# A change to a kernel

A Trainium2 kernel in Tile. Each change is traced through the code before it is run; then its result is given, and at the end why.

## The inputs

From the reference program:

~~~python
D_MODEL = 1024
BATCH = 1
SEQ = 256
DEPTH = 1
DEC_BATCH = 8
DEC_SEQ = 4
PAST_LEN = 1024
PAGE_SIZE = 128
D_PLE = 256
A_GROUPS = 4
A_WIDTH = 128
A_CHUNK = 128
A_DIM = A_GROUPS * A_WIDTH
B_HEADS = 8
B_HEAD_DIM = 64
B_DIM = B_HEADS * B_HEAD_DIM
MOBA_BLOCK = 256
MOBA_TOPK = 3
Q_BLOCK = 64
D_FF = 4 * D_MODEL
IN_DIM = 2 * A_DIM + 3 * B_DIM
EPS = 1e-6
kernel_name = "hymba_gmlp_moba_decode_step"
_drawn_inputs = setup_inputs
def setup_inputs(seed: int = 0) -> dict:
    key = jax.random.key(seed)
    ks = jax.random.split(key, 24)
    n_pages = PAST_LEN // PAGE_SIZE
    n_used = DEC_BATCH * n_pages
    n_pool = n_used + (n_used + 3) // 4
    f32 = jnp.float32
    nrm = lambda k, shp, sc: jax.random.normal(k, shp, f32) * sc
    gain = lambda k, shp: 1.0 + 0.05 * jax.random.normal(k, shp, f32)
    page_table = jax.random.permutation(ks[6], n_pool)[:n_used].reshape(DEC_BATCH, n_pages).astype(jnp.int32)
    return {
        "x_prompt": nrm(ks[0], (BATCH, SEQ, D_MODEL), 1.0),
        "x_sample": nrm(ks[1], (DEC_BATCH, DEC_SEQ, D_MODEL), 1.0),
        "p_prompt": nrm(ks[2], (DEPTH, BATCH, SEQ, D_PLE), 1.0),
        "p_sample": nrm(ks[3], (DEPTH, DEC_BATCH, DEC_SEQ, D_PLE), 1.0),
        "cache_k": nrm(ks[4], (DEPTH, n_pool, PAGE_SIZE, B_HEADS, B_HEAD_DIM), 1.0),
        "cache_v": nrm(ks[5], (DEPTH, n_pool, PAGE_SIZE, B_HEADS, B_HEAD_DIM), 1.0),
        "page_table": page_table,
        "ln1": gain(ks[7], (DEPTH, D_MODEL)),
        "w_in": nrm(ks[8], (DEPTH, D_MODEL, IN_DIM), D_MODEL ** -0.5),
        "a_v_norm": gain(ks[9], (DEPTH, A_GROUPS, A_WIDTH)),
        "a_ws": nrm(ks[10], (DEPTH, A_GROUPS, A_CHUNK, A_CHUNK), A_CHUNK ** -0.5),
        "a_bs": gain(ks[11], (DEPTH, A_GROUPS, A_CHUNK)),
        "q_norm": gain(ks[12], (DEPTH, B_HEAD_DIM)),
        "k_norm": gain(ks[13], (DEPTH, B_HEAD_DIM)),
        "w_out": nrm(ks[14], (DEPTH, A_DIM + B_DIM, D_MODEL), (A_DIM + B_DIM) ** -0.5),
        "ln2": gain(ks[15], (DEPTH, D_MODEL)),
        "w_up": nrm(ks[16], (DEPTH, D_MODEL, D_FF), D_MODEL ** -0.5),
        "w_down": nrm(ks[17], (DEPTH, D_FF, D_MODEL), D_FF ** -0.5),
        "ln3": gain(ks[18], (DEPTH, D_MODEL)),
        "w_ple_gate": nrm(ks[19], (DEPTH, D_MODEL, D_MODEL), D_MODEL ** -0.5),
        "w_ple_proj": nrm(ks[20], (DEPTH, D_PLE, D_MODEL), D_PLE ** -0.5),
        "ple_norm": gain(ks[21], (DEPTH, D_MODEL)),
    }
def setup_inputs(seed=0):
    import zlib
    import numpy as np
    out = dict(_drawn_inputs(seed))
    spreads = {}
    factors = {'a_bs': 2.705, 'q_norm': 8.0, 'ln3': 8.0, 'ple_norm': 3.587}
    for name, (base, spread) in spreads.items():
        noise = np.random.default_rng([zlib.crc32(name.encode()), seed]).standard_normal(out[name].shape)
        drawn = base * np.exp(spread * noise) if base else spread * noise
        out[name] = __import__('jax').numpy.asarray(drawn.astype(out[name].dtype))
    for name, factor in factors.items():
        out[name] = (out[name] * factor).astype(out[name].dtype)
    return out
~~~

## The kernel

This version passes the check below. Lines that stand in the diff are not repeated here, as marked.

~~~python
from contextlib import ExitStack
import concourse.bass as bass
import concourse.tile as tile
from concourse import mybir
from concourse._compat import with_exitstack
F32 = mybir.dt.float32
F32R = mybir.dt.float32r
I32 = mybir.dt.int32
AF = mybir.ActivationFunctionType
OP = mybir.AluOpType
AX = mybir.AxisListType
N = 288
NP = 256
NS = 32
D = 1024
EPS = 1e-6
SCALE = 0.125
NEG = -1e30
NRAW = 4
NHI = 3
# ... lines 21 to 38 stand in the diff
                     y_o, k_o, vp_o, vs_o, s_o):
    nc = tc.nc
    pe, act, dve, pool, sp = nc.tensor, nc.scalar, nc.vector, nc.gpsimd, nc.sync
    sb = ctx.enter_context(tc.tile_pool(name="sb", bufs=1))
    ps = ctx.enter_context(tc.tile_pool(name="ps", bufs=1, space=bass.MemoryType.PSUM))
    uid = [0]
    def stile(shape, tag, bufs=1, dt=F32):
        uid[0] += 1
        return sb.tile(shape, dt, name=f"{tag}_{uid[0]}", tag=tag, bufs=bufs)
    def ptile(tag, bufs):
        uid[0] += 1
        return ps.tile([128, 512], F32, name=f"{tag}_{uid[0]}", tag=tag, bufs=bufs)
    def mm_ps():
        return ptile("mm", 3)
    def misc_ps():
        return ptile("misc", 3)
    def s_ps():
        return ptile("S", 2)
    def tmp():
# ... lines 58 to 70 stand in the diff
    first = stile([128, 1], "first")
    act.activation(first, eps, AF.Abs_reciprocal_sqrt)
    heps = stile([128, 1], "heps")
    dve.memset(heps, -0.5 * EPS)
    ln1 = lambda k: vec_sb[:, k:k + 1]
    ln2 = lambda k: vec_sb[:, 8 + k:9 + k]
    ln3 = lambda k: vec_sb[:, 16 + k:17 + k]
    plen = lambda k: vec_sb[:, 24 + k:25 + k]
    avn = lambda k: vec_sb[:, 32 + k:33 + k]
# ... lines 80 to 161 stand in the diff
        due(1)
        if unit is not None:
# ... lines 164 to 184 stand in the diff
    def split(dh, dl, src, scale=None):
        if scale is None:
            act.activation(dh, src, AF.Copy)
            dve.tensor_tensor(dl, src, dh.bitcast(F32), OP.subtract)
        else:
            act.activation(dh, src, AF.Copy, scale=scale)
# ... lines 191 to 197 stand in the diff
        act.activation(y, ss, AF.Abs_reciprocal_sqrt, bias=eps, scale=1.0 / count)
        act.activation(v, ss, AF.Identity, bias=heps, scale=-0.5 / count)
        act.activation(y2, y, AF.Square)
        return y, v, y2
    def rsqrt_dve(r, y, v, y2):
        dve.tensor_tensor(v, v, y2, OP.mult)
        dve.scalar_tensor_tensor(r, v, 1.5, y, OP.add, OP.mult)
    def g_rstd(name, acc):
        t = rsqrt_act(stat(acc, ones), D)
        yield 0
        st[name] = stile([128, N], "rs", 2)
        rsqrt_dve(st[name], *t)
    st = {}
    def k8(c, A, B, p=None):
        p = mm_ps() if p is None else p
        for k in range(8):
# ... lines 214 to 219 stand in the diff
    load_w(0, 2)
    load_x(act, 1, 2)
    load_x(act, 2, 4)
    load_x(act, 4, 6)
    load_w(1, 2)
    load_w(2, 2)
# ... lines 226 to 231 stand in the diff
    xacc = tmp()
    warm = misc_ps()
    for _ in range(NWARM):
        pe.matmul(warm[:, 0:128], lhsT=ones, rhs=ones, start=True, stop=True)
    qp = [s_ps(), s_ps(), mm_ps(), mm_ps()]
    for c in range(4):
        for i in range(2):
            k = 2 * c + i
            split(Ah[:, k], Al[:, k], h[:, k], ln1(k))
            split_hi(c, 512 * i, 512 * i + 512)
            split_lo(c, 512 * i, 512 * i + 512)
            for j in range(4):
                s = slice(512 * i + 128 * j, 512 * i + 128 * j + 128)
# ... lines 245 to 251 stand in the diff
    for _ in g_rstd("r1", xacc):
        pass
    def load_p():
        t = stile([128, 4 * N], "T5")
        p_sb = t[:, :2 * N].rearrange("p (k n) -> p k n", k=2)
        act.dma_start(p_sb, pT)
        t = stile([128, 4 * N], "T6").bitcast(F32R)
        st["p"] = [t[:, 2 * N * i:2 * N * i + 2 * N].rearrange("p (k n) -> p k n", k=2) for i in range(2)]
        split(*st["p"], p_sb)
    def u_ple(c, i):
        ph, pl = st["p"]
        ps = []
        for j in range(4):
            p = mm_ps() if j % 2 else misc_ps()
            ps.append(p)
            for k in range(2):
                s = slice(512 * k + 128 * j, 512 * k + 128 * j + 128)
                mm3(p[:, :N], hi[c][:, s], lo[c][:, s], ph[:, k], pl[:, k], k == 0, k == 1)
# ... lines 270 to 286 stand in the diff
        rsqrt_dve(r, *t)
        for m in range(8):
            yield 1
            dve.scalar_tensor_tensor(e[:, m], e[:, m], plen(m), r, OP.mult, OP.mult)
    def in_tile(c, name, tag):
        j = c % 4
        if j == 0:
            st[name] = stile([128, 4, N], tag)
        return j, st[name][:, j]
    def u_qk(c, name, tag, g):
        p = qp[c][:, :N] if c < 4 else k8(c, Ah, Al)
        yield 1
        j, dst = in_tile(c, name, tag)
# ... lines 300 to 311 stand in the diff
                src = dst[pp, NP:N].rearrange("p (b q) -> p b q", b=8)
                if hh:
                    act.activation(Qb[pp, j, :, :, 2 * j + hh], src, AF.Copy)
                else:
                    dve.tensor_copy(Qb[pp, j, :, :, 2 * j + hh], src)
# ... lines 317 to 324 stand in the diff
    vn_s = stile([NS, 512], "vns")
    def u_v(c):
        p = k8(c, Ah, Al)
# ... lines 328 to 349 stand in the diff
                r = tmp()
                rsqrt_dve(r, *ts[j % 2])
                dst = st["a"][:, j]
# ... lines 353 to 375 stand in the diff
        pe.matmul(p[:, NP:N], lhsT=an[0:NS, 256:384], rhs=abd_sb[:, g, :], start=True, stop=True)
        yield 1
        Mh, Ml = mix()
        t = tmp()
        dve.tensor_tensor(t[:, :NP].rearrange("p (c t) -> p c t", c=2), p[:, :NP].rearrange("p (c t) -> p c t", c=2),
                          abs_sb[:, g:g + 1, :].to_broadcast([128, 2, 128]), OP.add)
        dve.tensor_tensor(t[:, NP:].rearrange("p (b t) -> p b t", b=8), p[:, NP:N].rearrange("p (b t) -> p b t", b=8),
                          abs_sb[:, g:g + 1, 0:4].to_broadcast([128, 8, 4]), OP.add)
        dve.tensor_tensor(t, t, st["u"][:, g], OP.mult)
# ... lines 385 to 448 stand in the diff
            st[f"S{n // 2}"] = s_ps()
        S = st[f"S{n // 2}"]
        c0 = 256 * (n % 2)
        for j in range(4):
            for b in range(4):
                q0 = 256 * j + 128 * g + 32 * b
# ... lines 455 to 466 stand in the diff
            st["bm"] = stile([128, 5], "bm", 2)
            st["ow"] = stile([128, NS], "ow", 2)
        bs, bm, ow = st["bs"], st["bm"], st["ow"]
        dve.tensor_reduce(bs[:, n:n + 1], S[:, c0:c0 + 256], AX.X, OP.add)
        dve.tensor_reduce(bm[:, n:n + 1], S[:, c0:c0 + 256], AX.X, OP.max)
        if n < 3:
            return
        S0, S1 = st["S0"], st["S1"]
        dve.tensor_tensor(ow, po[:, 0:NS], omask[:, 32 * g:32 * g + 32], OP.add)
        dve.tensor_reduce(bm[:, 4:5], ow, AX.X, OP.max)
        P = stile([128, 4 * N], "T4" if g else "T5")
        s1 = stile([128, 8], "s1", 2)
        w4 = stile([128, 4], "w4", 2)
        b5 = stile([128, 5], "b5", 2)
        dve.tensor_reduce(s1[:, 0:1], bs, AX.X, OP.min)
        dve.scalar_tensor_tensor(w4, bs, s1[:, 0:1], iota, OP.is_le, OP.mult)
        dve.tensor_reduce(s1[:, 1:2], w4, AX.X, OP.max)
        dve.tensor_scalar(b5[:, 0:4], w4, s1[:, 1:2], NEG, op0=OP.is_equal, op1=OP.mult)
        dve.memset(b5[:, 4:5], 0.0)
        dve.tensor_tensor(bm, bm, b5, OP.add)
        dve.tensor_reduce(s1[:, 2:3], bm, AX.X, OP.max)
        dve.tensor_scalar(b5, b5, s1[:, 2:3], SCALE, op0=OP.subtract, op1=OP.mult)
        sm = stile([128, 5], "sm", 2)
        for n in range(4):
            act.activation(P[:, 256 * n:256 * n + 256], (S0, S1)[n // 2][:, 256 * (n % 2):256 * (n % 2) + 256],
                           AF.Exp, bias=b5[:, n:n + 1], scale=SCALE, accum_out=sm[:, n:n + 1])
        act.activation(P[:, 1024:1056], ow, AF.Exp, bias=b5[:, 4:5], scale=SCALE, accum_out=sm[:, 4:5])
        yield 0
        rs = stile([128, 1], "rsum", 2)
# ... lines 496 to 517 stand in the diff
            for b in range(4):
                pe.matmul(st["O"][32 * b:32 * b + 32, :], lhsT=PT[0:NS, 1024 + 32 * b:1056 + 32 * b], rhs=vn_s,
                          start=True, stop=False, tile_position=(0, 32 * b))
        O = st["O"]
        for j in range(2):
            for b in range(4):
                c = 128 * (2 * n + j) + 32 * b
# ... lines 525 to 546 stand in the diff
            p = mm_ps()
            P.append(p)
            for k in range(4):
                s = slice(256 * k + 128 * jj, 256 * k + 128 * jj + 128)
                mm3(p[:, :N], hi[c][:, s], lo[c][:, s], Mh[:, 4 * half + k], Ml[:, 4 * half + k], k == 0, k == 3)
        yield 1
        for jj in range(2):
            m = 2 * i + jj
            dve.tensor_tensor(h[:, m], h[:, m], P[jj][:, :N], OP.add)
            if half:
                if jj == 0:
                    st[f"L{i}"] = stile([128, 4 * N], f"T{i + 1}")
                t = st[f"L{i}"].bitcast(F32R).rearrange("p (k s n) -> p k s n", k=2, s=2)
                residual(m, t[:, jj, 0], t[:, jj, 1], ln2(m))
    def residual(m, dh, dl, g):
        split(dh, dl, h[:, m], g)
        if m == 0:
            st["acc"] = stile([128, N], "acc", 1)
            act.activation(st["acc"], h[:, m], AF.Square)
        else:
# ... lines 567 to 575 stand in the diff
        dve.tensor_tensor(aws_sb, aws_sb, tri[:, None, :].to_broadcast([128, 4, 128]), OP.mult)
        dve.tensor_tensor(abd_sb, abd_sb, tri[0:NS, None, 0:NS].to_broadcast([NS, 4, NS]), OP.mult)
    in_units = (
        lambda c: u_qk(c, "q", "T2", qng), lambda c: u_qk(c, "k", "T3", kng), u_v, u_u, u_a,
    )
    def u_w(c):
        if c < 20:
            return in_units[c // 4](c)
        if PLE <= c < PLE + 2:
            return u_ple(c, c - PLE)
        half, i = divmod(c - 20 - 2 * (c > PLE), 4)
        return u_out(c, half, i)
    for c in range(4):
        resume(u_w(c))
    wn, kn, cnt = 4, 0, {"G": 0, "A": 0}
    for op in ORDER:
        if op == "w":
# ... lines 593 to 606 stand in the diff
            load_p()
        elif op == "s":
            tc.keep_in_program_order(sp.dma_start(s_o, st["a"][:, :, NP:N]))
        elif op == "S":
            for o, t in ((k_o, st["k"]), (vp_o, vn_p), (vs_o, vn_s)):
                tc.keep_in_program_order(sp.dma_start(o, t))
    hid = []
    for s in range(4):
        t = stile([128, 4096], "kv", NKV)
        hid += [t[:, 2 * N * i:2 * N * i + 2 * N] for i in range(7)]
    for nm in ("T5", "T6"):
        t = stile([128, 4 * N], nm)
        hid += [t[:, 2 * N * i:2 * N * i + 2 * N] for i in range(2)]
    hid = [t.bitcast(F32R).rearrange("p (s n) -> p s n", s=2) for t in hid]
    class Parts:
        def __init__(self, s):
            self.s = s
        def __getitem__(self, ix):
            k = ix[1]
            return st[f"L{k // 2}"].bitcast(F32R).rearrange("p (k s n) -> p k s n", k=2, s=2)[:, k % 2, self.s]
    def u_up(c, m):
        if m == 1:
            yield from ()
        p = k8(c, Parts(0), Parts(1))
        yield 2 if m == 0 else 1
        t, r = tmp(), tmp()
        dve.tensor_tensor(t, p, st["r2"], OP.mult)
        dve.scalar_tensor_tensor(r, t, 0.0, t, OP.max, OP.mult)
# ... lines 635 to 642 stand in the diff
            st["dp"] = mm_ps()
        p = st["dp"]
        for k in range(8):
            s = slice(128 * k, 128 * k + 128)
            x = hid[8 * kg + k]
            mm3(p[:, :N], hi[c][:, s], lo[c][:, s], x[:, 0], x[:, 1], kg == 0 and k == 0, kg == 3 and k == 7)
        if kg < 3:
            return
        yield 1
        dve.tensor_tensor(h[:, m], h[:, m], p[:, :N], OP.add)
        residual(m, Gh[:, m], Gl[:, m], ln3(m))
    def u_gate(c, m):
        p = k8(c, Gh, Gl)
        yield 2 if m == 0 else 1
        t = tmp()
        for n in (slice(0, N),) if m < 7 else (slice(0, N // 2), slice(N // 2, N)):
# ... lines 659 to 670 stand in the diff
        wn += 1
    Gh = stile([128, 8, N], "Ah", dt=F32R)
    Gl = stile([128, 8, N], "Al", dt=F32R)
    for m in range(8):
        for kg in range(4):
            step(u_dn(wn, m, kg), wn)
# ... lines 677 to 702 stand in the diff
           ln2, w_up, w_down, ln3, w_ple_gate, w_ple_proj, ple_norm):
    import numpy as np
    import concourse.bacc as _bacc
    from concourse.bass_utils import run_bass_kernel_spmd as _run
    A = lambda a: np.asarray(a)
    x = np.concatenate([A(x_prompt).reshape(NP, D), A(x_sample).reshape(NS, D)])
    p = np.concatenate([A(p_prompt).reshape(NP, 256), A(p_sample).reshape(NS, 256)])
    feat = lambda a: a.T.reshape(-1, 128, N).transpose(1, 0, 2)
    def chunks(m, kt, nf):
        a = A(m)
        a = a.reshape(a.shape[0] // (128 * kt), kt, 128, a.shape[1] // nf, nf)
        return a.transpose(3, 0, 2, 1, 4).reshape(-1, 128, 1024)
    wi = A(w_in)[0]
    cols = [wi[:, s:s + 512] for s in (1024, 1536, 2048, 0, 512)]
    wo = A(w_out)[0]
    head = np.concatenate([chunks(cols[0], 2, 512)] + [chunks(c, 8, 128) for c in cols[1:]] + [chunks(wo[:512], 4, 256), chunks(wo[512:], 4, 256)])
    wall = np.concatenate(
        [head[:PLE], chunks(A(w_ple_proj)[0], 2, 512), head[PLE:], chunks(A(w_up)[0], 8, 128),
         chunks(A(w_down)[0], 8, 128), chunks(A(w_ple_gate)[0], 8, 128)])
    kc = A(cache_k)[0].reshape(NPOOL, 128, 4, 2, 64).transpose(0, 3, 4, 2, 1).reshape(NPOOL, 128, 512)
    vc = A(cache_v)[0].reshape(NPOOL, 128, 512)
    c8 = lambda a: A(a).reshape(-1, 128).T
    vec = np.concatenate([c8(ln1), c8(ln2), c8(ln3), c8(ple_norm), A(a_v_norm)[0].T,
                          np.tile(A(q_norm)[0], 2)[:, None], np.tile(A(k_norm)[0], 2)[:, None]], axis=1)
    ws = A(a_ws)[0]
    aws = ws.transpose(2, 0, 1)
    abd = np.zeros((8, 4, 4, 8, 4), np.float32)
    for b in range(8):
        abd[b, :, :, b, :] = ws[:, :4, :4].transpose(2, 0, 1)
    ins = {
        "w": wall, "xT": feat(x), "pT": feat(p), "kT": kc, "vP": vc,
        "pt": A(page_table).reshape(1, 64), "vec": vec, "const": _constants(),
        "aws": aws, "abd": abd.reshape(NS, 4, NS), "abs": A(a_bs)[0],
    }
    ins = {k: np.ascontiguousarray(v) for k, v in ins.items()}
    outs = {"y_o": (128, 8, N), "k_o": (128, 4, N), "vp_o": (128, 2, 512), "vs_o": (NS, 512), "s_o": (128, 4, NS)}
    nc = _bacc.Bacc("TRN2", target_bir_lowering=False, num_devices=1)
    args = [nc.dram_tensor(k, v.shape, mybir.dt.from_np(v.dtype), kind="ExternalInput").ap() for k, v in ins.items()]
    args += [nc.dram_tensor(k, s, F32, kind="ExternalOutput").ap() for k, s in outs.items()]
    with tile.TileContext(nc) as tc:
        tile_decode_step(tc, *args)
    r = _run(nc, [ins], core_ids=[0]).results[0]
    tok = lambda a: np.ascontiguousarray(np.asarray(a).transpose(2, 1, 0).reshape(a.shape[2], -1))
    y, k, s = (tok(r[n]) for n in ("y_o", "k_o", "s_o"))
    vp = np.ascontiguousarray(np.asarray(r["vp_o"]).transpose(1, 0, 2))
    return (y[:NP].reshape(1, NP, D), y[NP:].reshape(8, 4, D),
            k[:NP].reshape(1, 1, NP, 8, 64), vp.reshape(1, 1, NP, 8, 64),
            k[NP:].reshape(1, 8, 4, 8, 64), np.asarray(r["vs_o"]).reshape(1, 8, 4, 8, 64),
            s.reshape(1, 8, 4, 4, 128))
~~~

## The check

Each version is built for the chip and then run in the instruction-level simulator with its race detector on. The run must end, and the outputs must be finite and agree with the reference within bounds. A version can fail by a data race, a semaphore race, a deadlock, NaN or inf, wrong values, a read of memory that it has not written, or a refusal by the build. The simulator fills memory that was never written with NaN and refuses most reads of bytes that still belong to an earlier tile. Tile gives a tile its slot at its first write; tiles of one tag take their slots in the order in which the code first writes them, while other ready work may be reordered; a deadlock over slots is found when the kernel is built.

## Change 1, to the kernel above

~~~diff
--- before.py
+++ after.py
@@ -21,18 +21,10 @@
 NKV = 4
 NTMP = 7
 PLE = 24
-NWARM = 9
-W_HOLD = 24
-PAGE_HOLD = 126
-LEAD = 2
+NWARM = 10
 NPOOL = 80
-QUEUES_START = "ssssssss"
-N_START = 2
-QUEUES = "ssspspsp"
-QUEUES_END = "sapppspa"
 ORDER = (
-    "w w w m T T T w w w w w w w w T w w - w w w T - T G G s T G A G T w T T T A A - A - T w - "
-    "T T w w T T P w S w w w w w"
+    "w w m T w w T w w T w w T w w w T w w T w w T A w T S A T A T G G T G G T A w w T w T w T T s P w w w w w w"
 ).split()
 @with_exitstack
 def tile_decode_step(ctx: ExitStack, tc: tile.TileContext, w, xT, pT, kT, vP, pt, vec, const, aws, abd, abs_,
@@ -58,13 +50,14 @@
         return stile([128, N], "tmp", NTMP)
     pt_sb = stile([1, 64], "pt", dt=I32)
     vec_sb = stile([128, 38], "vec")
-    cst = stile([128, 604], "const")
+    cst = stile([128, 732], "const")
     aws_sb = stile([128, 4, 128], "aws")
     abd_sb = stile([NS, 4, NS], "abd")
     abs_sb = stile([128, 4, 128], "abs")
     ones = stile([128, 128], "ones")
     eps = stile([128, 1], "eps")
     pool.dma_start(pt_sb, pt)
+    dve.tensor_scalar(pt_sb, pt_sb, NPOOL - 1, 0, op0=OP.min, op1=OP.max)
     sp.dma_start(vec_sb, vec)
     dve.memset(ones, 1.0)
     dve.memset(eps, EPS)
@@ -80,82 +73,85 @@
     qng = vec_sb[:, 36:37]
     kng = vec_sb[:, 37:38]
     ident = cst[:, 0:128]
-    cmask = cst[:, 128:256]
-    blk = cst[:, 256:384]
-    omask = cst[:, 384:448]
-    hmask = cst[:, 448:456]
-    sel = cst[:, 456:472]
-    iota = cst[:, 472:476]
-    tri = cst[:, 476:604]
+    cmask = cst[:, 128:384]
+    blk = cst[:, 384:512]
+    omask = cst[:, 512:576]
+    hmask = cst[:, 576:584]
+    sel = cst[:, 584:600]
+    iota = cst[:, 600:604]
+    tri = cst[:, 604:732]
     h = stile([128, 8, N], "h")
-    e = stile([128, 8, N], "e")
+    early = stile([128, 8 * N], "e")
     Qbd = stile([128, 4 * N], "T6")
     pool.memset(Qbd, 0.0)
     Qb = Qbd[:, :1024].rearrange("p (j b q h) -> p j b q h", j=4, b=8, q=4, h=8)
     NW = w.shape[0]
     raw, hi, lo = {}, {}, {}
     def load_w(c, parts=1):
-        if c >= NW or c in raw:
-            return
         raw[c] = stile([128, 1024], "raw", NRAW)
         n = 1024 // parts
         for i in range(parts):
             sp.dma_start(raw[c][:, n * i:n * i + n], w[c][:, n * i:n * i + n])
     def split_hi(c, a=0, b=1024):
-        if c >= NW:
-            return
         if a == 0:
             hi[c] = stile([128, 1024], "hi", NHI, F32R)
         act.activation(hi[c][:, a:b], raw[c][:, a:b], AF.Copy)
     def split_lo(c, a=0, b=1024):
-        if c >= NW:
-            return
         if a == 0:
             lo[c] = stile([128, 1024], "lo", NHI, F32R)
         dve.tensor_tensor(lo[c][:, a:b], raw[c][:, a:b], hi[c][:, a:b].bitcast(F32), OP.subtract)
-    kvt = {}
-    pace = {"pe": 0.0, "dma": 0.0, "page": 0, "used": 0, "w": 8, "split": 4, "wn": 0}
-    def load_pages(us, tile_needed=-1):
-        pace["pe"] += us
-        while pace["page"] < 128:
-            t, i = divmod(pace["page"], 8)
-            if t >= pace["used"] + NKV or (t > tile_needed and pace["dma"] >= pace["pe"] + LEAD):
+    kvt, pages = {}, {}
+    def load_page(t, i):
+        if i == 0:
+            kvt[t] = stile([128, 4096], "kv", NKV)
+        g, kind, n = t // 8, (t // 4) % 2, t % 4
+        idx = (4 * g + i // 2) * 8 + 2 * n + i % 2
+        if idx // 4 not in pages:
+            pages[idx // 4] = nc.values_load_multi_w_load_instructions(
+                pt_sb[0:1, idx // 4 * 4:idx // 4 * 4 + 4], (sp.engine,), min_val=0, max_val=NPOOL - 1,
+                skip_runtime_bounds_check_because="the table is clamped to the pool on the chip")[1]
+        src = (vP if kind else kT)[bass.ds(pages[idx // 4][idx % 4], 1)].rearrange("o p f -> p (o f)")
+        sp.dma_start(kvt[t][:, 512 * i:512 * (i + 1)], src)
+    loads = []
+    cur = {"load": 0, "used": 0, "split": 4, "wn": 0, "pe": 0.0}
+    def pump():
+        while cur["load"] < len(loads):
+            kind, n, i = loads[cur["load"]]
+            if n >= (cur["split"] + NRAW if kind == "w" else cur["used"] + NKV):
                 return
-            if i == 0:
-                kvt[t] = stile([128, 4096], "kv", NKV)
-            g, kind, n = t // 8, (t // 4) % 2, t % 4
-            b4, j = i // 2, i % 2
-            eng = {"s": sp, "p": pool, "a": act}[(QUEUES_START if t < N_START else QUEUES if t < 13 else QUEUES_END)[i]]
-            idx = (4 * g + b4) * 8 + 2 * n + j
-            page = eng.value_load(pt_sb[0:1, idx:idx + 1], min_val=0, max_val=NPOOL - 1)
-            src = (vP if kind else kT)[bass.ds(page, 1)].rearrange("o p f -> p (o f)")
-            eng.dma_start(kvt[t][:, 512 * i:512 * (i + 1)], src)
-            pace["page"] += 1
-            pace["dma"] += 0.73
+            if kind == "w":
+                load_w(n)
+            else:
+                load_page(n, i)
+            cur["load"] += 1
     pending = []
     def resume(gen):
         r = next(gen, None)
-        if r is not None:
-            pending.append([int(r), 2 if r == 0 else int(2 * r) % 2, gen])
+        if r is None:
+            return
+        if isinstance(r, tuple):
+            pending.append([0, 1, cur["pe"] + r[0], gen])
+        else:
+            pending.append([r, 0 if r else 2, 0.0, gen])
     def due(phase):
         while True:
-            q = next((q for q in pending if q[0] == 0 and q[1] == phase), None)
+            q = next((q for q in pending if q[0] == 0 and q[1] == phase and q[2] <= cur["pe"]), None)
             if q is None:
                 return
             pending.remove(q)
-            resume(q[2])
-    def step(unit=None, weights=None, us=2.95):
+            resume(q[3])
+            if phase == 1:
+                due(2)
+    def step(unit=None, weights=None):
         if weights is not None:
-            pace["wn"] = weights
-            for c in range(pace["split"], weights + 1):
-                load_w(c)
-                split_hi(c)
-                split_lo(c)
-                pace["split"] = c + 1
-        ahead = [c for c in range(pace["split"], pace["wn"] + 3) if c in raw]
+            cur["wn"] = weights
+            while cur["split"] <= weights:
+                split_hi(cur["split"])
+                split_lo(cur["split"])
+                cur["split"] += 1
+        ahead = [c for c in range(cur["split"], cur["wn"] + 3) if c in raw]
         for c in ahead:
             split_hi(c)
-            pace["split"] = c + 1
         for q in pending:
             q[0] = max(q[0] - 1, 0)
         due(0)
@@ -164,21 +160,32 @@
             resume(unit)
         for c in ahead:
             split_lo(c)
-        for c in range(pace["w"], pace["split"] + NRAW):
-            if c in raw or c >= NW:
-                pace["w"] = c + 1
-            elif c < W_HOLD or pace["page"] >= PAGE_HOLD:
-                load_w(c)
-                pace["w"] = c + 1
-                pace["dma"] += 1.46
-            else:
-                break
-        load_pages(us)
+            cur["split"] = c + 1
+        pump()
         due(2)
+    def need(*names):
+        while any(done.get(k, 0) < n for k, n in names):
+            assert pending, names
+            for q in list(pending):
+                if q in pending:
+                    pending.remove(q)
+                    resume(q[3])
     def drain():
         while pending:
+            for q in pending:
+                q[2] = 0.0
             step()
+    done = {}
+    def finish(name):
+        done[name] = done.get(name, 0) + 1
+    def mm(out, lhsT, rhs, us, **kw):
+        pe.matmul(out, lhsT=lhsT, rhs=rhs, **kw)
+        cur["pe"] += us
+    def tr(out, src, us=0.11):
+        pe.transpose(out, src, ident)
+        cur["pe"] += us
     def mm3(out, wh, wl, xh, xl, start, stop):
+        cur["pe"] += 0.4
         pe.matmul(out, lhsT=wh, rhs=xh, start=start, stop=False)
         pe.matmul(out, lhsT=wh, rhs=xl, start=False, stop=False)
         pe.matmul(out, lhsT=wl, rhs=xh, start=False, stop=stop)
@@ -191,7 +198,7 @@
             dve.scalar_tensor_tensor(dl, src, scale, dh.bitcast(F32), OP.mult, OP.subtract)
     def stat(src, lhsT):
         p = misc_ps()
-        pe.matmul(p[:, :N], lhsT=lhsT, rhs=src, start=True, stop=True)
+        mm(p[:, :N], lhsT, src, 0.49, start=True, stop=True)
         return p[:, :N]
     def rsqrt_act(ss, count):
         y, v, y2 = tmp(), tmp(), tmp()
@@ -214,6 +221,16 @@
             s = slice(128 * k, 128 * k + 128)
             mm3(p[:, :N], hi[c][:, s], lo[c][:, s], A[:, k], B[:, k], k == 0, k == 7)
         return p[:, :N]
+    def plan():
+        wn, kn = 4, 0
+        for op in ORDER:
+            if op == "w":
+                loads.append(("w", wn, 0))
+                wn += 1
+            elif op == "T":
+                loads.extend(("t", kn, i) for i in range(8))
+                kn += 1
+        loads.extend(("w", c, 0) for c in range(wn, NW))
     def load_x(eng, a, b):
         eng.dma_start(h[:, a:b], xT[:, a:b])
     load_x(act, 0, 1)
@@ -226,6 +243,7 @@
     load_w(3, 2)
     load_x(sp, 6, 8)
     sp.dma_start(cst, const)
+    plan()
     Ah = stile([128, 8, N], "Ah", dt=F32R)
     Al = stile([128, 8, N], "Al", dt=F32R)
     sqx = [stile([128, 4, N], "T2"), stile([128, 4, N], "T3")]
@@ -245,7 +263,7 @@
                 mm3(qp[j][:, :N], hi[c][:, s], lo[c][:, s], Ah[:, k], Al[:, k], k == 0, k == 7)
         if c % 2:
             act.activation(sqx[c // 2], h[:, 2 * c - 2:2 * c + 2], AF.Square)
-        load_w(4 + c)
+    pump()
     dve.tensor_tensor(sqx[0], sqx[0], sqx[1], OP.add)
     dve.tensor_tensor(sqx[0][:, 0:2], sqx[0][:, 0:2], sqx[0][:, 2:4], OP.add)
     dve.tensor_tensor(xacc, sqx[0][:, 0], sqx[0][:, 1], OP.add)
@@ -270,17 +288,21 @@
             if j % 2:
                 if j == 3:
                     yield 1
+                if "e" not in st:
+                    st["e"] = stile([128, 8, N], "e")
+                e = st["e"]
                 for jj in (j - 1, j):
                     act.activation(e[:, 4 * i + jj], ps[jj][:, :N], AF.Copy)
     def g_embed():
         acc = stile([128, N], "acc", 1)
+        e = st["e"]
         act.activation(acc, e[:, 0], AF.Square)
         for m in range(1, 8):
             yield 1
             q = tmp()
             act.activation(q, e[:, m], AF.Square)
             dve.tensor_tensor(acc, acc, q, OP.add)
-        yield 1.5
+        yield (3.0,)
         t = rsqrt_act(stat(acc, ones), D)
         yield 0
         r = stile([128, N], "rs", 2)
@@ -300,12 +322,13 @@
         dve.tensor_tensor(dst, p, st["r1"], OP.mult)
         sq = tmp()
         act.activation(sq, dst, AF.Square)
-        yield 2.5 if c in (2, 3) else 1.5
+        yield (2.2,)
         t = rsqrt_act(stat(sq, blk), 64)
         yield 0
         r = tmp()
         rsqrt_dve(r, *t)
         dve.scalar_tensor_tensor(dst, dst, g, r, OP.mult, OP.mult)
+        finish(name)
         if name == "q":
             for hh in range(2):
                 pp = slice(64 * hh, 64 * hh + 64)
@@ -317,8 +340,8 @@
     def nat(src, dst_p, dst_s):
         p = misc_ps()
         for c in range(2):
-            pe.transpose(p[:, 128 * c:128 * c + 128], src[:, 128 * c:128 * c + 128], ident)
-        pe.transpose(p[0:NS, 256:384], src[:, NP:N], ident)
+            tr(p[:, 128 * c:128 * c + 128], src[:, 128 * c:128 * c + 128])
+        tr(p[0:NS, 256:384], src[:, NP:N])
         act.activation(dst_p, p[:, 0:256].rearrange("p (c f) -> p c f", c=2), AF.Copy)
         act.activation(dst_s, p[0:NS, 256:384], AF.Copy)
     vn_p = stile([128, 2, 512], "vnp")
@@ -328,22 +351,23 @@
         yield 1
         j, dst = in_tile(c, "v", "T4")
         dve.tensor_tensor(dst, p, st["r1"], OP.mult)
-        yield 1.5
+        yield (2.0,)
         f = slice(128 * j, 128 * j + 128)
         nat(dst, vn_p[:, :, f], vn_s[:, f])
+        finish("v")
     def u_a(c):
         p = k8(c, Ah, Al)
         yield 1
         j, dst = in_tile(c, "a", "T5")
         dve.tensor_tensor(dst, p, st["r1"], OP.mult)
         act.activation(dst, dst, AF.Gelu_apprx_tanh)
-        sq = stile([128, 384], "PP" if j < 2 else "PPT", 2)[:, :N]
+        sq = early[:, 384 * j:384 * j + N]
         act.activation(sq, dst, AF.Square)
         st[f"sq{j}"] = sq
         if j < 3:
             return
         for i in range(2):
-            yield 1.5
+            yield (2.5,)
             ts = [rsqrt_act(stat(st[f"sq{j}"], ones), 128) for j in (2 * i, 2 * i + 1)]
             yield 0
             for j in (2 * i, 2 * i + 1):
@@ -353,23 +377,27 @@
                 dve.scalar_tensor_tensor(dst, dst, avn(j), r, OP.mult, OP.mult)
         for j in range(4):
             if j % 2 == 0:
-                yield 1.5
-            t = stile([128, 384], "PP" if j < 2 else "PPT", 2)
+                yield (3.0,)
+            t = early[:, 384 * j:384 * j + 384]
             st[f"an{j}"] = t
             nat(st["a"][:, j], t[:, :256].rearrange("p (c f) -> p c f", c=2), t[0:NS, 256:384])
+            finish("a")
     def u_u(c):
         p = k8(c, Ah, Al)
         yield 1
         j, dst = in_tile(c, "u", "T1")
         dve.tensor_tensor(dst, p, st["r1"], OP.mult)
         act.activation(dst, dst, AF.Gelu_apprx_tanh)
+        finish("u")
     def mix():
         if "m" not in st:
             st["m"] = (stile([128, 8, N], "Ah", dt=F32R), stile([128, 8, N], "Al", dt=F32R))
         return st["m"]
     def u_g(g):
+        need(("u", 4), ("a", 4))
         an = st[f"an{g}"]
         p = misc_ps()
+        cur["pe"] += 1.0
         for c in range(2):
             pe.matmul(p[:, 128 * c:128 * c + 128], lhsT=an[:, 128 * c:128 * c + 128], rhs=aws_sb[:, g, :],
                       start=True, stop=True)
@@ -385,64 +413,61 @@
         act.activation(Mh[:, g], t, AF.Copy)
         yield 0
         dve.tensor_tensor(Ml[:, g], t, Mh[:, g].bitcast(F32), OP.subtract)
+        finish("g")
     def u_A(j):
         qn, kn = st["q"], st["k"]
+        need(("q", 4), ("k", 4))
         S = [misc_ps(), misc_ps()]
         for q0, c0, n in ((0, 0, 128), (128, 256, 256)):
             for hh in range(2):
                 pp = slice(64 * hh, 64 * hh + 64)
-                pe.matmul(S[hh][:, c0:c0 + n], lhsT=qn[pp, j, q0:q0 + 128], rhs=kn[pp, j, 0:n], start=True, stop=False,
-                          tile_position=(64 * hh, 0))
-            for hh in range(2):
-                pe.matmul(S[hh][:, c0 + n - 128:c0 + n], lhsT=mask_r[:, 0:128], rhs=mask_r[:, 128:256],
-                          start=False, stop=True)
+                mm(S[hh][:, c0:c0 + n], qn[pp, j, q0:q0 + 128], kn[pp, j, 0:n], 0.21, start=True, stop=True,
+                   tile_position=(64 * hh, 0))
         yield 1
         mx = stile([128, 4], "pmx", 2)
         sm = stile([128, 4], "psm", 2)
         if j % 2:
-            t = stile([128, 4 * N], "T5")
-            P = [t[:, 0:384], t[:, 384:768]]
+            P = [early[:, 1536:1920], early[:, 1920:2304]]
         else:
             P = [stile([128, 384], "PP", 2) for _ in range(2)]
         for hh in range(2):
-            dve.tensor_reduce(mx[:, 2 * hh:2 * hh + 1], S[hh][:, 0:128], AX.X, OP.max)
-            dve.tensor_reduce(mx[:, 2 * hh + 1:2 * hh + 2], S[hh][:, 256:512], AX.X, OP.max)
+            for i, (a, b) in enumerate(((0, 128), (256, 512))):
+                dve.tensor_tensor_reduce(P[hh][:, 128 * i:128 * i + b - a], S[hh][:, a:b], cmask[:, 256 - b + a:], 1.0,
+                                         -3e38, OP.add, OP.max, mx[:, 2 * hh + i:2 * hh + i + 1])
         dve.tensor_scalar(mx, mx, -SCALE, None, op0=OP.mult)
         for hh in range(2):
-            act.activation(P[hh][:, 0:128], S[hh][:, 0:128], AF.Exp, bias=mx[:, 2 * hh:2 * hh + 1], scale=SCALE,
-                           accum_out=sm[:, 2 * hh:2 * hh + 1])
-            act.activation(P[hh][:, 128:384], S[hh][:, 256:512], AF.Exp, bias=mx[:, 2 * hh + 1:2 * hh + 2],
-                           scale=SCALE, accum_out=sm[:, 2 * hh + 1:2 * hh + 2])
+            for i, (a, b) in enumerate(((0, 128), (128, 384))):
+                act.activation(P[hh][:, a:b], P[hh][:, a:b], AF.Exp, bias=mx[:, 2 * hh + i:2 * hh + i + 1], scale=SCALE,
+                               accum_out=sm[:, 2 * hh + i:2 * hh + i + 1])
         yield 0
         dve.reciprocal(sm, sm)
         for hh in range(2):
-            dve.tensor_scalar(P[hh][:, 0:128], P[hh][:, 0:128], sm[:, 2 * hh:2 * hh + 1], None, op0=OP.mult)
-            dve.tensor_scalar(P[hh][:, 128:384], P[hh][:, 128:384], sm[:, 2 * hh + 1:2 * hh + 2], None, op0=OP.mult)
-        yield 1.5
-        if j % 2:
-            t = stile([128, 4 * N], "T1")
-            PT = [t[:, 0:384], t[:, 384:768]]
-        else:
-            PT = [stile([128, 384], "PPT", 2) for _ in range(2)]
+            for i, (a, b) in enumerate(((0, 128), (128, 384))):
+                dve.tensor_scalar(P[hh][:, a:b], P[hh][:, a:b], sm[:, 2 * hh + i:2 * hh + i + 1], None, op0=OP.mult)
+        yield (6.0,)
+        PT = [stile([128, 384], "PPT", 4) for _ in range(2)]
         for hh in range(2):
             p = misc_ps()
             for c in range(3):
-                pe.transpose(p[:, 128 * c:128 * c + 128], P[hh][:, 128 * c:128 * c + 128], ident)
+                tr(p[:, 128 * c:128 * c + 128], P[hh][:, 128 * c:128 * c + 128])
             if hh:
                 dve.tensor_copy(PT[hh], p[:, 0:384])
             else:
                 act.activation(PT[hh], p[:, 0:384], AF.Copy)
-        yield 1.5
+        yield (2.0,)
+        need(("v", 4), ("a", 4))
         Mh, Ml = mix()
         p = misc_ps()
         for kt, n in ((0, 256), (1, 128)):
             for hh in range(2):
                 f = slice(128 * j + 64 * hh, 128 * j + 64 * hh + 64)
-                pe.matmul(p[64 * hh:64 * hh + 64, 256 - n:256], lhsT=vn_p[:, kt, f], rhs=PT[hh][:, 256 * kt:256 * kt + n],
-                          start=kt == 0, stop=kt == 1, tile_position=(0, 64 * hh))
+                mm(p[64 * hh:64 * hh + 64, 256 - n:256], vn_p[:, kt, f], PT[hh][:, 256 * kt:256 * kt + n], 0.21,
+                   start=kt == 0, stop=kt == 1, tile_position=(0, 64 * hh))
         yield 1
         split(Mh[:, 4 + j, :NP], Ml[:, 4 + j, :NP], p[:, 0:256])
+        finish("A")
     def u_K(t):
+        need(("q", 4))
         g, n = t // 8, t % 4
         kt = kvt[t].rearrange("p (b j c s) -> p b j c s", b=4, j=2, c=4)
         if n % 2 == 0:
@@ -455,12 +480,14 @@
                 pe.matmul(S[32 * b:32 * b + 32, c0:c0 + 256].rearrange("p (j s) -> p j s", j=2),
                           lhsT=Qbd[:, q0:q0 + 32], rhs=kt[:, b, :, j, :],
                           start=j == 0, stop=j == 3, tile_position=(0, 32 * b))
+        cur["pe"] += 1.9
         if n == 3:
+            need(("k", 4))
             po = misc_ps()
             for j in range(4):
                 pe.matmul(po[:, 0:NS], lhsT=Qbd[:, 256 * j + 128 * g:256 * j + 128 * g + 128],
                           rhs=st["k"][:, j, NP:N], start=j == 0, stop=j == 3)
-        pace["used"] += 1
+        cur["used"] += 1
         yield 1
         if n == 0:
             st["bs"] = stile([128, 4], "bs", 2)
@@ -496,22 +523,25 @@
         dve.tensor_reduce(rs, sm, AX.X, OP.add)
         dve.reciprocal(rs, rs)
         st[f"rs{g}"] = rs
-        yield 2.5
+        yield (5.5,)
         PT = stile([128, 4 * N], "PT")
         for i in range(2):
             p = misc_ps()
             for c in range(4):
-                pe.transpose(p[:, 128 * c:128 * c + 128], P[:, 512 * i + 128 * c:512 * i + 128 * c + 128], ident)
+                tr(p[:, 128 * c:128 * c + 128], P[:, 512 * i + 128 * c:512 * i + 128 * c + 128])
             if i:
                 dve.tensor_copy(PT[:, 512 * i:512 * i + 512], p)
             else:
                 act.activation(PT[:, 512 * i:512 * i + 512], p, AF.Copy)
         p = misc_ps()
-        pe.transpose(p[0:NS, 0:128], P[:, 1024:1056], ident)
+        tr(p[0:NS, 0:128], P[:, 1024:1056])
         dve.tensor_copy(PT[0:NS, 1024:1152], p[0:NS, 0:128])
         st[f"PT{g}"] = PT
+        finish(f"PT{g}")
     def u_V(t):
         g, n = t // 8, t % 4
+        need((f"PT{g}", 1), ("v", 4))
+        cur["pe"] += 1.9
         PT, vt = st[f"PT{g}"], kvt[t]
         if n == 0:
             st["O"] = s_ps()
@@ -525,22 +555,25 @@
                 v0 = 512 * (2 * b + j)
                 pe.matmul(O[32 * b:32 * b + 32, :], lhsT=PT[:, c:c + 32], rhs=vt[:, v0:v0 + 512],
                           start=False, stop=n == 3 and j == 1, tile_position=(0, 32 * b))
-        pace["used"] += 1
+        cur["used"] += 1
         if n < 3:
             return
         yield 1
         Om = stile([128, 4 * N], "T4")[:, :512]
         dve.scalar_tensor_tensor(Om.rearrange("p (h d) -> p h d", h=8), O.rearrange("p (h d) -> p h d", h=8),
                                  st[f"rs{g}"], hmask[:, :, None].to_broadcast([128, 8, 64]), OP.mult, OP.mult)
-        yield 1.5
+        yield (1.6,)
         Mh, Ml = mix()
         p = misc_ps()
+        cur["pe"] += 0.9
         for j in range(4):
             pe.matmul(p[:, 16 * j:16 * j + 16], lhsT=Om[:, 128 * j:128 * j + 128], rhs=sel, start=True, stop=True)
         yield 1
         tk = slice(NP + 16 * g, NP + 16 * g + 16)
         split(Mh[:, 4:8, tk], Ml[:, 4:8, tk], p[:, 0:64].rearrange("p (j t) -> p j t", j=4))
+        finish("O")
     def u_out(c, half, i):
+        need(("g", 4), *((("A", 4), ("O", 2)) if half else ()))
         Mh, Ml = mix()
         P = []
         for jj in range(2):
@@ -567,9 +600,7 @@
             q = tmp()
             act.activation(q, h[:, m], AF.Square)
             dve.tensor_tensor(st["acc"], st["acc"], q, OP.add)
-    mask_r = stile([128, 256], "maskr", dt=F32R)
     def mask_aws():
-        act.activation(mask_r, cst[:, 0:256], AF.Copy)
         tc.keep_in_program_order(pool.dma_start(aws_sb, aws))
         tc.keep_in_program_order(pool.dma_start(abd_sb, abd))
         tc.keep_in_program_order(pool.dma_start(abs_sb, abs_.partition_broadcast(128)))
@@ -593,14 +624,13 @@
             step(u_w(wn), wn)
             wn += 1
         elif op == "T":
-            load_pages(0, kn)
-            step((u_V if (kn // 4) % 2 else u_K)(kn), us=2.1)
+            step((u_V if (kn // 4) % 2 else u_K)(kn))
             kn += 1
         elif op in "GA":
-            step((u_g if op == "G" else u_A)(cnt[op]), us=1.0 if op == "G" else 2.0)
+            step((u_g if op == "G" else u_A)(cnt[op]))
             cnt[op] += 1
         elif op == "-":
-            step(us=0.5)
+            step()
         elif op == "m":
             mask_aws()
         elif op == "P":
@@ -635,8 +665,8 @@
         act.activation(hid[m][:, 0], r, AF.Copy)
         yield 0
         dve.tensor_tensor(hid[m][:, 1], r, hid[m][:, 0].bitcast(F32), OP.subtract)
-    def rstd_at(n, name):
-        yield n + 0.5
+    def rstd_at(us, name):
+        yield (us,)
         yield from g_rstd(name, st["acc"])
     def u_dn(c, m, kg):
         if kg == 0:
@@ -659,12 +689,12 @@
             dve.tensor_tensor(t[:, n], p[:, n], st["r3"][:, n], OP.mult)
             act.activation(t[:, n], t[:, n], AF.Sigmoid)
         for n in (slice(0, N),) if m < 7 else (slice(0, N // 2), slice(N // 2, N)):
-            dve.tensor_tensor(t[:, n], t[:, n], e[:, m, n], OP.mult)
+            dve.tensor_tensor(t[:, n], t[:, n], st["e"][:, m, n], OP.mult)
             dve.tensor_tensor(h[:, m, n], t[:, n], h[:, m, n], OP.add)
             sp.dma_start(y_o[:, m, n], h[:, m, n])
     for m in range(32):
         if m == 1:
-            resume(rstd_at(1, "r2"))
+            resume(rstd_at(0.0, "r2"))
         if m == 4:
             resume(g_embed())
         step(u_up(wn, m), wn)
@@ -677,26 +707,33 @@
             wn += 1
     for m in range(8):
         if m == 1:
-            resume(rstd_at(1, "r3"))
+            resume(rstd_at(0.0, "r3"))
         step(u_gate(wn, m), wn)
         wn += 1
     drain()
+    in_order(tc, mybir.EngineType.PE)
+    in_order(tc, mybir.EngineType.SP)
+def in_order(tc, engine):
+    found = [i for i in tc.nc.cur_bb.bb.instructions if i.engine == engine]
+    for a, b in zip(found, found[1:]):
+        tc.add_manual_dep(b, a.name, mybir.DependencyInfo(mybir.DependencyClass.NoSync, mybir.DependencyReason.DATA),
+                          reason="in_order")
 def _constants():
     import numpy as np
-    c = np.zeros((128, 604), np.float32)
+    c = np.zeros((128, 732), np.float32)
     i = np.arange(128)
     c[:, 0:128] = np.eye(128)
-    c[:, 128:256] = np.where(i[None, :] <= i[:, None], 0.0, NEG)
-    c[:, 256:384] = (i[:, None] // 64 == i[None, :] // 64)
+    c[:, 256:384] = np.where(i[None, :] <= i[:, None], 0.0, NEG)
+    c[:, 384:512] = (i[:, None] // 64 == i[None, :] // 64)
     b4, q = i // 32, (i % 32) // 8
     for g in range(2):
         key = np.arange(32)
         ok = (key[None, :] // 4 == (4 * g + b4)[:, None]) & (key[None, :] % 4 <= q[:, None])
-        c[:, 384 + 32 * g:416 + 32 * g] = np.where(ok, 0.0, NEG)
-    c[:, 448:456] = (i[:, None] % 8 == np.arange(8)[None, :])
-    c[:, 456:472] = (i[:, None] // 8 == np.arange(16)[None, :])
-    c[:, 472:476] = np.arange(1, 5)[None, :]
-    c[:, 476:604] = (i[None, :] >= i[:, None])
+        c[:, 512 + 32 * g:544 + 32 * g] = np.where(ok, 0.0, NEG)
+    c[:, 576:584] = (i[:, None] % 8 == np.arange(8)[None, :])
+    c[:, 584:600] = (i[:, None] // 8 == np.arange(16)[None, :])
+    c[:, 600:604] = np.arange(1, 5)[None, :]
+    c[:, 604:732] = (i[None, :] >= i[:, None])
     return c
 def kernel(x_prompt, x_sample, p_prompt, p_sample, cache_k, cache_v, page_table,
            ln1, w_in, a_v_norm, a_ws, a_bs, q_norm, k_norm, w_out,
~~~

### Trace

1. Hunks in order.
 - Constants: NWARM becomes 10, the queue and pace constants go, and ORDER is new.
 - `cst` grows to 732 columns, `pt_sb` is clamped on DVE, and `cmask` becomes 256 wide.
 - `early` is one [128, 2304] tile in tag "e". The real `e` comes later in the same tag.
 - Loads go through `loads`, `plan` and `pump`, and all pages are issued on SP.
 - `pending` entries gain a PE-time target. `need`/`finish` force units. `mm`/`tr`/`mm3` count PE time.
 - `u_a` keeps sq/an in `early`. `u_A` puts the mask in a DVE reduce, odd P in `early`, and PT in tag "PPT" with 4 slots.
 - `u_K`, `u_V`, `u_out`, `u_g`: `need`, and in `u_K` and `u_V` timed yields. `mask_r` is removed.
 - The end adds `in_order` for PE and SP. `_constants` is relaid.

2. Constants. Offsets 128, 384, 512, 576, 584, 600, 604, 732 agree between `cst` slices and `_constants`. Columns 128:256 are zero and 256:384 hold the causal mask. For n=128, `cmask[:, 256 - b + a:]` starts at 128+... with a=0, b=128: 128, so it takes 128:384 of `cmask`? `cmask` is 256 wide, so it takes its columns 128:256, the causal half. For (256, 512) it starts at 0 and takes zeros, then causal. Shapes match, and the mask is right.

3. ORDER counts. "w" occurs 26 times (4..29), "T" 16, "A" 4, "G" 4. NW = 4+16+4+2+4+32+32+8 = 102. `plan` lists loads in consumption order, so everything before an item is consumed when it is needed. The conditions `n < split + NRAW` and `n < used + NKV` then hold, and `pump` runs at each step's end. Raw slot n-4 has its splits emitted before load n. In-order SP adds no cycle here.

4. Does anything touch `early` after `e` is first written? `e` is first written in unit 24. The last user is A3, whose transposes fall near w22, and u_out(26)'s `need` comes later than that. The u_g reads of `an` are earlier too. By the time estimates, no `early` access follows `e`.

5. PPT slots. Tag "PPT" has 4 slots, two per A unit. A2's PT therefore needs two slots back, A0's or A1's, which requires the final matmuls of the unit that holds them (`rhs=PT[hh]...`). Is A0's final stage always emitted before A2's? The schedule has to be run by hand. Let X be `cur["pe"]` at the end of step w19.
 - w19: due(0) runs A0's softmax. No timed entry is pending, so A0's `yield 0` resumes in the closing due(2), giving A0 target X+6.0. u_a(19) yields 1.
 - T7 (kn=7): due(0) runs u_a(19), target X+2.5. The unit adds 1.9, pe X+1.9.
 - A1: due(0) runs Om of V7, target X+3.5. The unit has 4 matmuls at 0.21, pe X+2.74.
 - T8: due(1) takes u_a, two stats, pe X+3.72. The inner due(2) gives A1 target X+9.72 and u_a target X+6.22. V7 adds 0.9, pe X+4.62. K8 adds 1.9, pe X+6.52.
 - A2: due(1) takes A0 and makes its 6 transposes, pe X+7.18, target X+9.18. Then u_a makes two stats, pe X+8.16, and stops at `yield (3.0,)` before any `nat`, target X+11.16. The A2 unit brings pe to X+9.0.
 - T9: due(0) runs A2's softmax, writing PP after A0's transposes, so PP's 2 slots are safe. Nothing is due at 9.0. K9 gives pe X+10.9. A2's target is X+16.9.

6. First "G" step, due(1). Pending order is A1 (9.72), A0 (9.18), u_a (11.16), A2 (16.9); A1 was appended before A0.
 - A1 is resumed: transposes fill PPT tiles 3 and 4, pe X+11.56, and A1 is appended again at 13.56.
 - A0 is next and reaches `need(("v", 4), ("a", 4))`. `done["a"]` is 0, because `finish("a")` stands inside the loop over j and u_a has not reached it.

7. What does `need` resume? It walks `list(pending)` = u_a, A2, A1 with no regard to time.
 - u_a: nat 0 and 1, count 2, then yields at j=2.
 - A2: its transposes and copies write PPT tiles 5 and 6, then it yields.
 - A1: it enters its own `need`, whose list is u_a, A2. u_a runs nat 2 and 3, count 4. The `for` goes on, since only the outer `while` tests the count, and resumes A2. A2's `need` holds, and A2's value matmuls reading PPT 5 and 6 are emitted.
 - A1's value matmuls follow, then A0's after the outer loop ends.
 PE code order is thus: A2 transposes, A2 value matmuls, A1 value matmuls, A0 value matmuls.

8. Slots. PPT tiles 1 to 4 belong to A0 and A1, all first written earlier. The copies `act.activation(PT[hh], p[:, 0:384], AF.Copy)` and `dve.tensor_copy(PT[hh], ...)` of A2 need a slot, and each slot is held until A0's or A1's value matmuls are done. Could the scheduler lift those above A2's? `in_order(tc, mybir.EngineType.PE)` adds an edge from each PE instruction to the one before it, so it cannot. The cycle is: A2 PT write → slot of A0's PT → A0 value matmul → A2 value matmul (in order) → A2 PT write.

9. Could step 5's sums be off enough to matter? A0's `need` finds its counts met, and forces nothing, only if u_a's two nat pairs both precede its last stage. They need 3.0 twice after X+8.16, while A0 is due at X+9.18. That gap is wide. If A0's last stage came one step later, `need` would still force A2's transposes.

10. Other places, briefly. `mix()` in V7 comes after k8(19) in code, so the old Ah/Al can be released. T4, T5, T6 reuse follows the last readers in code. The clamp on `pt_sb` writes int32 page numbers under 80, exact in fp32. `tensor_tensor_reduce` takes one PSUM and one SBUF input, within the one-PSUM-input rule of the Trainium skill's PSUM page. Its output P is in SBUF.

11. Weighing. The only fault met is the slot cycle on PPT, created by the forced resumption and sealed by the PE ordering edges. It depends on no data and no run-time schedule, so the build should find it before anything runs. The forecast is a deadlock.

Verdict before the run: it deadlocks (chance of passing: 6 in 100).

### Result

The version deadlocked.

~~~text
DeadlockException: Deadlock detected!
Tile T5_320_2011 (needed by I-2012, InstDMACopy from kernel.py::275) is waiting for a slot of tag 'T5' of pool 'sb' (bufs=1); all of that tag's slots are held by T5_184_1187.
Tile PPT_257_1608 (needed by I-1614, InstActivation from kernel.py::456) is waiting for a slot of tag 'PPT' of pool 'sb' (bufs=4); all of that tag's slots are held by PPT_229_1495, PPT_230_1496, PPT_251_1584, PPT_252_1585.
Tile kv_271_1689 (needed by I-1690, InstDMACopy from kernel.py::114) is waiting for a slot of tag 'kv' of pool 'sb' (bufs=4); all of that tag's slots are held by kv_190_1276, kv_198_1381, kv_224_1477, kv_249_1566.
Tile hi_295_1834 (needed by I-1835, InstActivation from kernel.py::98) is waiting for a slot of tag 'hi' of pool 'sb' (bufs=3); all of that tag's slots are held by hi_201_1397, hi_202_1399, hi_288_1786.
If the tiles on a line above must be live at the same time, raise bufs= for their tag or give some of them another tag.
  line 779, in kernel: with tile.TileContext(nc) as tc:
~~~

## Trying a fix

Steps 5 to 8 found it: `PPT_257_1608`, wanted by I-1614, is A2's first `PT`, and the four holders are the `PT` tiles of A0 and A1. The `("a", 4)` in `u_A` forces A2 before A0's releasing matmuls. The other lines are waits downstream.

~~~diff
--- before.py
+++ after.py
@@ -456,5 +456,5 @@
                 act.activation(PT[hh], p[:, 0:384], AF.Copy)
         yield (2.0,)
-        need(("v", 4), ("a", 4))
+        need(("v", 4))
         Mh, Ml = mix()
         p = misc_ps()
~~~

A0's value matmuls now precede A2's transposes, even when `u_g` then forces A2, so A2 gets A0's two slots and A3 gets A1's. No space is added; six slots would cost 3072 bytes per partition. `mix()` still follows `k8(19)`, since V7 calls it after w19. The risks are a shifted order over `misc` and `tmp`, and a second fault hidden behind the deadlock, which never let the simulator run. Chance of passing: 77 in 100.

The patched version passed the check.

The patched version built and passed the check, without a run on a chip, so A0's and A1's slots now come free in time for A2 and A3. The patch cures the fault at the one call that closed the cycle. It gives up the explicit guard that an A unit's `mix()` follows `u_a`; this `ORDER` supplies that order. `need` in `u_g`, while its counts are unmet, still forces every unit on the pending list, whatever its time target, which another `ORDER` could turn into a cycle again.

## Why change 1 failed

A slot comes free only after the last read of its tile. Once `in_order` pins PE to code order, that read must not stand behind work that needs the slot. This follows from the code and the message. Before the change there was neither a `need` that forced other units nor a PE chain: each A stage came due a fixed number of steps after the one before.

The trace in hindsight. The forecast was right. Step 7 decided it, by running `need` over u_a, A2, A1, and step 8 closed the cycle. The message also settles the doubt in step 9 whether the time sums were close enough: two pairs of slots were held and the third pair's first write was stuck. The first run left open the estimate in step 4 about `early` and `e` and the reuse claims in step 10, since no program was built. The patched version keeps those lines and passed, which bears them out for its own emission order.

To carry over. When an engine is pinned to code order, list the order in which its instructions are emitted, forced ones included. For each new tile that finds all slots of its tag taken, check that the last read which frees a slot does not stand, in that order, behind an instruction that waits for the new tile's write. A first write that comes earlier in the code than that read is harmless when the read does not depend on it, directly, through the order or through a slot.
